# A change to a kernel

A Trainium2 kernel in Tile. Each change is traced through the code before it is run; then its result is given, and at the end why.

## The inputs

From the reference program:

~~~python
D_MODEL = 1024
BATCH = 1
SEQ = 2048
DEPTH = 2
GRID_W = 64
CTX_LEN = 256
HEAD_DIM = 64
MIX_WIDTH = D_MODEL
GROUP_WIDTH = MIX_WIDTH // 2
N_Q_HEADS = GROUP_WIDTH // HEAD_DIM
N_KV_HEADS = N_Q_HEADS // 4
KV_WIDTH = N_KV_HEADS * HEAD_DIM
HYENA_WIDTH = GROUP_WIDTH
HYENA_ORDER = 2
HYENA_SHORT_CONV = 3
HYENA_EMB = 33
HYENA_HIDDEN = 64
HYENA_DECAY_TARGET = 1e-2
HYENA_SHORT_DECAY_PCT = 0.3
HYENA_LONG_DECAY_PCT = 1.5
Q_BLOCK = 128
WINDOW = 128
NA_ROWS = 8
NA_COLS = 16
ROPE_THETA = 10000.0
EPS = 1e-6
NEG_INF = -1e30
N_EVEN = (DEPTH + 1) // 2
N_ODD = DEPTH // 2
EVEN_SPLITS = (GROUP_WIDTH, KV_WIDTH, KV_WIDTH, (HYENA_ORDER + 1) * HYENA_WIDTH, GROUP_WIDTH, HYENA_WIDTH)
ODD_SPLITS = (GROUP_WIDTH, KV_WIDTH, KV_WIDTH, GROUP_WIDTH, GROUP_WIDTH, GROUP_WIDTH, GROUP_WIDTH, GROUP_WIDTH)
IN_WIDTH = sum(EVEN_SPLITS)
kernel_name = "hybrid_flow_backbone"
_drawn_inputs = setup_inputs
def setup_inputs(seed: int = 0) -> dict:
    key = jax.random.key(seed)
    keys = iter(jax.random.split(key, 32))
    def nrm(shape, std):
        return std * jax.random.normal(next(keys), shape, jnp.float32)
    n_filter_out = HYENA_ORDER * 2 * HYENA_WIDTH
    n_hy_in = (HYENA_ORDER + 1) * HYENA_WIDTH
    return {
        'x': nrm((BATCH, SEQ, D_MODEL), 1.0),
        'c': nrm((BATCH, D_MODEL), 1.0),
        'ctx': nrm((BATCH, CTX_LEN, D_MODEL), 1.0),
        'c_ctx': nrm((D_MODEL,), 1.0),
        'norm_g': 1.0 + nrm((DEPTH, D_MODEL), 0.1),
        'w_ada': nrm((DEPTH, D_MODEL, 3 * D_MODEL), D_MODEL ** -0.5),
        'b_ada': nrm((DEPTH, 3 * D_MODEL), 0.01),
        'w_in': nrm((DEPTH, D_MODEL, IN_WIDTH), D_MODEL ** -0.5),
        'w_out': nrm((DEPTH, MIX_WIDTH, D_MODEL), MIX_WIDTH ** -0.5),
        'glob_q_norm': 1.0 + nrm((N_EVEN, HEAD_DIM), 0.1),
        'glob_k_norm': 1.0 + nrm((N_EVEN, HEAD_DIM), 0.1),
        'hy_conv_w': nrm((N_EVEN, HYENA_SHORT_CONV, n_hy_in), HYENA_SHORT_CONV ** -0.5),
        'hy_conv_b': nrm((N_EVEN, n_hy_in), 0.01),
        'hy_w1': nrm((N_EVEN, HYENA_EMB, HYENA_HIDDEN), HYENA_EMB ** -0.5),
        'hy_b1': nrm((N_EVEN, HYENA_HIDDEN), 0.01),
        'hy_w2': nrm((N_EVEN, HYENA_HIDDEN, HYENA_HIDDEN), HYENA_HIDDEN ** -0.5),
        'hy_b2': nrm((N_EVEN, HYENA_HIDDEN), 0.01),
        'hy_freq': 1.0 + nrm((N_EVEN, HYENA_HIDDEN), 0.1),
        'hy_w3': nrm((N_EVEN, HYENA_HIDDEN, n_filter_out), HYENA_HIDDEN ** -0.5),
        'hy_skip': nrm((N_EVEN, HYENA_ORDER, HYENA_WIDTH), 0.5),
        'win_q_norm': 1.0 + nrm((N_ODD, HEAD_DIM), 0.1),
        'win_k_norm': 1.0 + nrm((N_ODD, HEAD_DIM), 0.1),
        'win_sink': nrm((N_ODD, N_Q_HEADS), 0.5),
        'nat_q_norm': 1.0 + nrm((N_ODD, HEAD_DIM), 0.1),
        'nat_k_norm': 1.0 + nrm((N_ODD, HEAD_DIM), 0.1),
        'nat_rpb': nrm((N_ODD, N_Q_HEADS, 2 * NA_ROWS - 1, 2 * NA_COLS - 1), 0.1),
    }
def setup_inputs(seed=0):
    import zlib
    import numpy as np
    out = dict(_drawn_inputs(seed))
    spreads = {}
    factors = {'ctx': 8.0,
     'glob_q_norm': 8.0,
     'glob_k_norm': 8.0,
     'win_q_norm': 8.0,
     'win_k_norm': 21.414,
     'win_sink': 8.0,
     'nat_q_norm': 8.0,
     'nat_k_norm': 8.0,
     'nat_rpb': 200.0}
    for name, (base, spread) in spreads.items():
        noise = np.random.default_rng([zlib.crc32(name.encode()), seed]).standard_normal(out[name].shape)
        drawn = base * np.exp(spread * noise) if base else spread * noise
        out[name] = jnp.asarray(drawn.astype(out[name].dtype))
    for name, factor in factors.items():
        out[name] = (out[name] * factor).astype(out[name].dtype)
    return out
~~~

## The kernel

This version passes the check below. Parts that the changes do not touch are left out, as marked.

~~~python
import math
from contextlib import ExitStack
import numpy as np
import concourse.bass as bass
from concourse import mybir
from concourse.masks import make_identity
F32 = mybir.dt.float32
BF16 = mybir.dt.bfloat16
F32R = mybir.dt.float32r
AF = mybir.ActivationFunctionType
ALU = mybir.AluOpType
AX = mybir.AxisListType
PSUM = bass.MemoryType.PSUM
DRAM = bass.MemoryType.DRAM
P = 128
# ... lines 16 to 29 left out
def kern(ctx, tc, nc, I, C, out):
    cp = ctx.enter_context(tc.tile_pool(name="cp", bufs=1))
    dr = ctx.enter_context(tc.tile_pool(name="dr", bufs=1, space=DRAM))
    V, S, G, T = nc.vector, nc.scalar, nc.gpsimd, nc.tensor
    ident = cp.tile([P, P], F32, tag="ident", name="ident")
    make_identity(nc, ident)
    ones = cp.tile([P, P], F32, tag="ones", name="ones")
# ... lines 37 to 47 left out
    S.activation(th, cc, AF.Tanh, scale=0.5)
    V.scalar_tensor_tensor(out=th, in0=th, scalar=1.0, in1=cc, op0=ALU.add, op1=ALU.mult)
    for j in range(2):
        V.tensor_scalar(out=sil[:, :, j], in0=th[:, j, :], scalar1=0.5, scalar2=None, op0=ALU.mult)
# ... lines 52 to 67 left out
        for kt in range(8):
# ... lines 69 to 75 left out
        pt = ps.tile([P, 4, P], F32, tag=tags[0], name=f"adat_{layer}", bufs=tags[1])
# ... lines 77 to 88 left out
    def rsqrt(sb, y, v, w, tag, bufs=2):
# ... lines 90 to 92 left out
        V.tensor_tensor(out=t, in0=v, in1=y, op=ALU.mult)
        V.tensor_tensor(out=t, in0=t, in1=y, op=ALU.mult)
        V.tensor_scalar(out=t, in0=t, scalar1=-0.5, scalar2=1.5, op0=ALU.mult, op1=ALU.add)
        V.tensor_tensor(out=y, in0=y, in1=t, op=ALU.mult)
    def cmul(sb, Y, pX, pH, real0, nb=2):
        lo, hi = slice(0, 64), slice(64, P)
        X = sb.tile([P, 512], F32, tag="cmX", name="cmX", bufs=nb)
        A = sb.tile([P, 512], F32, tag="cmt", name="cmt", bufs=nb)
        S.copy(A, pX)
        S.copy(X[lo], pX[hi])
        S.copy(X[hi], pX[lo])
        V.tensor_tensor(out=A, in0=pH, in1=A, op=ALU.mult)
        V.tensor_tensor(out=X, in0=pH, in1=X, op=ALU.mult)
        V.tensor_tensor(out=Y[lo], in0=A[lo], in1=A[hi], op=ALU.subtract)
        V.tensor_tensor(out=Y[hi], in0=X[lo], in1=X[hi], op=ALU.add)
        if real0:
            V.tensor_copy(Y[0:1], A[0:1])
            V.tensor_copy(Y[64:65], A[64:65])
    fA = dr.tile([2, 64, 64, 512], F32, tag="fA", name="fA")
# ... lines 112 to 114 left out
    v0 = dr.tile([18, P, P], F32, tag="v0", name="v0")
# ... lines 116 to 118 left out
    zD = dr.tile([16, P, 512], F32, tag="zD", name="zD")
    XA = dr.tile([2, 64, 64, 512], F32, tag="XA", name="XA")
    XC = dr.tile([2, 32, 2, 64, 512], F32, tag="XC", name="XC")
# ... lines 122 to 134 left out
        V.tensor_reduce(out=ss[:, :nh], in_=sq[:, :n].rearrange("p (h d) -> p h d", d=64), axis=AX.X, op=ALU.add)
        V.tensor_scalar(out=ss[:, :nh], in0=ss[:, :nh], scalar1=1.0 / 64, scalar2=EPS, op0=ALU.mult, op1=ALU.add)
# ... lines 137 to 141 left out
        V.tensor_tensor(out=x3, in0=p3, in1=rs[:, :nh].unsqueeze(2).to_broadcast([P, nh, 64]), op=ALU.mult)
# ... lines 143 to 157 left out
        pt = pst.tile([P, 4, P], F32, tag="pt", name=f"pt{tt}", bufs=npt)
# ... lines 159 to 167 left out
        for kt in range(8):
# ... lines 169 to 172 left out
    rings = []
# ... lines 174 to 180 left out
        for kt in range(0, 8, m):
# ... lines 182 to 209 left out
        def gain(self, nm, sc=1.0):
# ... lines 211 to 235 left out
                pt = self.ps.tile([P, 4, P], F32, tag="pt", name="lnpt", bufs=self.npt)
# ... lines 237 to 275 left out
            def f(ps, tt):
                vt = self.rg.tile([P, 512], F32, tag="bo", name="vt", bufs=3)
                S.copy(vt, ps)
                nc.sync.dma_start(dst[tt], vt)
# ... lines 280 to 282 left out
            def f(ps, tt):
                qk_evac(self.sb, self.ps, ps[:, 0:128], 2, tt, dk[:, :, tt * P:(tt + 1) * P], (self.rp, gr), self.npt, self.r0)
                vt = self.sb.tile([P, P], F32, tag="vt", name="vt", bufs=2)
                S.copy(vt, ps[:, 128:256])
                nc.sync.dma_start(dv[tt], vt)
            return f
    def finish_y(sb, y, ft, t0, n, yT=yT, tags=("yhi", "ylo"), bufs=2, eng=None):
        hi = sb.tile([P, 512], F32R, tag=tags[0], name="yhi", bufs=bufs)
        lo = sb.tile([P, 512], F32R, tag=tags[1], name="ylo", bufs=bufs)
        S.copy(hi[:, :n], y)
        (eng or V).tensor_tensor(out=lo[:, :n], in0=y, in1=hi[:, :n].bitcast(F32), op=ALU.subtract)
        nc.sync.dma_start(yT[0, ft, :, t0:t0 + n], hi[:, :n].bitcast(F32))
        nc.sync.dma_start(yT[1, ft, :, t0:t0 + n], lo[:, :n].bitcast(F32))
    half = [slice(0, 64), slice(64, P)]
# ... lines 297 to 302 left out
        return sb.tile([P, 512], F32, tag="s", name=nm, bufs=SC)
# ... lines 304 to 306 left out
        V.tensor_scalar(out=a, in0=ps, scalar1=b, scalar2=fr, op0=ALU.add, op1=ALU.mult)
        V.tensor_scalar(out=k, in0=a, scalar1=1.0 / PI2, scalar2=MAGIC, op0=ALU.mult, op1=ALU.add)
        V.tensor_scalar(out=k, in0=k, scalar1=MAGIC, scalar2=None, op0=ALU.subtract)
        for c in (PIA, PIB):
            V.scalar_tensor_tensor(out=a, in0=k, scalar=-c, in1=a, op0=ALU.mult, op1=ALU.add)
        V.tensor_scalar(out=a, in0=a, scalar1=3.1415925, scalar2=-3.1415925, op0=ALU.min, op1=ALU.max)
# ... lines 313 to 315 left out
    def filter_loads(sb, ztiles):
        zf, ld = {}, []
        D = dict(zf=zf)
        def add(nm, t, *pairs):
            D[nm] = t
            ld.extend((lambda d=d, x=x: nc.sync.dma_start(d, x)) for d, x in pairs)
# ... lines 322 to 350 left out
        ld.append(lambda t=t: nc.sync.dma_start(t, C['dftAf']))
        return D, ld
    rc = [cp.tile([P, 2, 4], F32, tag=f"rc{i}", name=f"rc{i}") for i in range(2)]
    def filters(sb, ps, D):
        zf, w1, pc, w2, dl, dscc, w3, dsc, dA = (D[k] for k in ("zf", "w1", "pc", "w2", "dl", "dscc", "w3", "dsc", "dA"))
# ... lines 356 to 386 left out
        def taps(nq, mm, dcol, behind, ctxt):
# ... lines 388 to 390 left out
            for q in list(range(1, nq)) + [0]:
                dec = scr(sb, "dec")
                S.activation(dec, dl, AF.Exp, scale=dcol[:, q:q + 1])
                for o in range(2):
# ... lines 395 to 408 left out
                    if wait:
                        wait.pop()()
                    if q:
                        wait.append(late)
            if wait:
                wait.pop()()
# ... lines 415 to 450 left out
        def stage_a(o, q, st):
            pA = ps.tile([P, 512], F32, tag="x", name="pA", bufs=3)
            for i, (x, y) in enumerate(three):
                T.matmul(pA, (dAh, dAl)[x], st[y], start=(i == 0), stop=(i == 2))
            ev = scr(sb, "fev")
            cnt[0] += 1
            if cnt[0] % 2:
                V.tensor_copy(ev, pA)
            else:
                S.copy(ev, pA)
            nc.sync.dma_start(fA[o, 2 * q:2 * q + 2].rearrange("j c d -> (j c) d"), ev)
# ... lines 462 to 473 left out
        V.tensor_scalar(out=w[:, 8:12, :], in0=w[:, 8:12, :], scalar1=0.5, scalar2=None, op0=ALU.mult)
# ... lines 475 to 480 left out
        V.scalar_tensor_tensor(out=prm, in0=nat(u[:, 0:n]), scalar=w[:, k, 0:1], in1=prm, op0=ALU.mult, op1=ALU.add)
        V.scalar_tensor_tensor(out=prm, in0=nat(u[:, 2:n + 2]), scalar=w[:, k, 2:3], in1=prm, op0=ALU.mult, op1=ALU.add)
    def quarters(dst, even, odd):
        V.tensor_tensor(out=dst[:, 0], in0=even[:, 0], in1=even[:, 1], op=ALU.add)
        V.tensor_tensor(out=dst[:, 1], in0=even[:, 0], in1=even[:, 1], op=ALU.subtract)
        return [[dst[:, 0]], [dst[:, 1]], [odd[:, 0], odd[:, 1]], [odd[:, 0], odd[:, 1]]]
    def ctx_hyena(sb, ps):
        w = conv_weights(1)
        zc = sb.tile([P, 3, 2, 512], F32, tag="zc", name="zc")
        for part in range(3):
# ... lines 491 to 496 left out
            for t in range(2):
                pt = ps.tile([P, 4, P], F32, tag="x", name="ptc", bufs=3)
# ... lines 499 to 502 left out
        for o in range(2):
            Y = sb.tile([P, 4, 512], F32, tag="Yc", name="Yc", bufs=1)
# ... lines 505 to 510 left out
            hs, xs = quarters(tpc[:, 2:4], even, odd), quarters(sb.tile([P, 2, 512], F32, tag="te", name="xe", bufs=1), src, src)
            for m in range(4):
                dF = sb.tile([P, 2, P], F32, tag="dF", name="dF", bufs=2)
                nc.sync.dma_start(dF, C['dftF'][:, :, m * P:(m + 1) * P])
                pX = ps.tile([P, 512], F32, tag="x", name="pX", bufs=3)
                for kt, x in enumerate(xs[m]):
                    T.matmul(pX, dF[:, kt, :], x, start=(kt == 0), stop=(kt == len(xs[m]) - 1))
                pH = ps.tile([P, 512], F32, tag="x", name="pH", bufs=3)
# ... lines 519 to 521 left out
            zn = zc[:, 0]
# ... lines 523 to 530 left out
        for ct in range(4):
            pt = ps.tile([P, 4, P], F32, tag="x", name="pty", bufs=3)
            for t in range(2):
                T.transpose(pt[:, t, :], src[:, t, ct * P:(ct + 1) * P], ident)
            gt = sb.tile([P, 256], F32, tag="ucx", name="gt", bufs=2)
            nc.sync.dma_start(gt, g0[4 + ct, :, 2048:2304])
            y = sb.tile([P, 256], F32, tag="ucc", name="yc", bufs=5)
            V.tensor_tensor(out=y, in0=pt.rearrange("p a b -> p (a b)")[:, :256], in1=gt, op=ALU.mult)
            finish_y(sb, y, 4 + ct, 2048, 256, tags=("cmX", "cmt"), bufs=1)
    def first_stage(sb):
        dA = sb.tile([P, P], F32, tag="dA", name="dA")
        nc.sync.dma_start(dA, C['dftA'])
        hi = sb.tile([P, P], F32R, tag="dAh", name="dAh")
        lo = sb.tile([P, P], F32R, tag="dAl", name="dAl")
        S.copy(hi, dA)
        V.tensor_tensor(out=lo, in0=dA, in1=hi.bitcast(F32), op=ALU.subtract)
# ... lines 547 to 555 stand in the diff
        w = convw[0] = conv_weights(0)
        dA = first_stage(sb)[0]
        for part, ch in [(p, h) for p in range(2) for h in range(2)]:
            ucs = []
            for ct in (2 * ch, 2 * ch + 1):
                k = part * 4 + ct
                uc = sb.tile([P, 64, 32], F32, tag="uc", name="uc", bufs=4)
# ... lines 563 to 577 left out
            for g in range(0, 16, 2):
                if part == 0:
                    pt = pool2.tile([P, 2, 256], F32, tag="pt", name="ptz", bufs=2)
                else:
                    pt = ps.tile([P, 2, 256], F32, tag="x", name="ptz", bufs=3)
                for i in range(2):
                    for j in range(2):
                        T.transpose(pt[:, i, P * j:P * j + P], ucs[j][:, (g + i) * P:(g + i + 1) * P], ident)
                if part == 1:
                    if g % 4 == 0:
                        zt = etile().rearrange("p (g c) -> p g c", c=256)
                    S.copy(zt[:, g % 4:g % 4 + 2, :], pt)
                    if g % 4:
                        nc.sync.dma_start(zD[g - 2:g + 2, :, cs].rearrange("g p c -> p g c"), zt)
                    continue
                zt = [ztile(g // 2 % 2).rearrange("p (g c) -> p g c", c=256) for _ in range(2)]
                stack(zt, pt)
                ev = etile().rearrange("p (h g c) -> p h g c", h=2, c=256)
                for h in range(2):
                    pA = ps.tile([P, 2, 256], F32, tag="x", name="hpA", bufs=3)
# ... lines 598 to 635 stand in the diff
            for j in (0, 2):
                if j == 0:
                    V.scalar_tensor_tensor(out=y, in0=u[:, j:j + 512], scalar=w[:, k, j:j + 1], in1=y, op0=ALU.mult, op1=ALU.add)
                else:
                    t = sb.tile([P, 512], F32, tag="hzn", name="hx2", bufs=2)
# ... lines 641 to 695 stand in the diff
        def load_k(h):
            G.memset(K2[h][64:65].bitcast(F32), 1.0)
            for s in range(2):
                nc.sync.dma_start(K1[h][64 * s:64 * s + 64].bitcast(F32), qk0[8 + h, 0:64, :])
            nc.sync.dma_start(K2[h][0:64].bitcast(F32), qk0[8 + h, 64:128, :])
        CH = [(c, min(512, 2304 - c)) for c in range(0, 2304, 512)]
        def load_q(qb, hp):
            q1 = sb.tile([P, 2, 512], F32R, tag="Q1", name="Q1", bufs=3)
            q2 = sb.tile([65, 2, 512], F32R, tag="Q2", name="Q2", bufs=3)
            src = qk0[2 * hp:2 * hp + 2, :, qb * 512:qb * 512 + 512].rearrange("h p t -> p h t")
            nc.sync.dma_start(q1.bitcast(F32), src)
            nc.sync.dma_start(q2[0:64].bitcast(F32), src[0:64])
            mx = sb.tile([P, 8, 5], F32, tag="mx", name="mx", bufs=3)
            return q1, q2, mx
        def max_unit(hp, q, i):
            q1, q2, mx = q
# ... lines 712 to 806 stand in the diff
            if i + 1 < n:
                units[i + 1][0]()
            if 0 <= i < n:
                if units[i][1] is not None:
                    units[i][1]()
            if 0 <= i - 2 < n and units[i - 2][2] is not None:
                units[i - 2][2]()
    def gqa(A, load_q, k1, k2, vt, blocks, vblocks, mask, sink, G_, Y_):
        c0 = min(b[0] for b in blocks)
        nk = sum(b[2] for b in blocks)
        D = {}
        def scores(u):
            if u == 0:
                D["q"] = load_q()
                D["p"] = [A.p([P, 4, nk]) for _ in range(2)]
                D["den"] = A.sb.tile([P, 8], F32, tag="gden", name="gden", bufs=3)
                D["mx"] = A.sb.tile([P, 8], F32, tag="gmx", name="gmx", bufs=2)
            q1, q2 = D["q"]
            mx, den = D["mx"], D["den"]
# ... lines 826 to 848 left out
        def values():
            po = A.o("go")
            nv = len(vblocks)
            for i, kt in enumerate(vblocks):
                pT = []
                for kv in range(2):
                    pt = A.t("gpt")
                    for g in range(4):
                        T.transpose(pt[:, g, :], D["p"][kv][:, g, i * P:(i + 1) * P], ident)
                    t = A.pT("gpT")
                    (V.tensor_copy if kv and i % 2 == 0 else S.copy)(t, pt)
                    pT.append(t)
                for kv in range(2):
                    T.matmul(po[64 * kv:64 * kv + 64], vt[:, kt, kv * 64:kv * 64 + 64], pT[kv], start=(i == 0), stop=(i == nv - 1))
            D["po"] = po
            attn_norm(A, D)
# ... lines 865 to 874 left out
        gt = A.gt("ggt")
        for sl, g, _ in parts:
# ... lines 877 to 881 left out
        V.scalar_tensor_tensor(out=gt, in0=pr, scalar=0.5, in1=gt, op0=ALU.mult, op1=ALU.mult)
        y = D["o"]
        G.tensor_tensor(out=y, in0=y, in1=gt, op=ALU.mult)
        hi, lo = A.hl("ahi", F32R), A.hl("alo", F32R)
        S.copy(hi, y)
        G.tensor_tensor(out=lo, in0=y, in1=hi.bitcast(F32), op=ALU.subtract)
        for sl, _, st in parts:
# ... lines 889 to 892 left out
    def ctx_attn(sb, ps):
        q1 = sb.tile([P, 8, 256], F32R, tag="q1", name="cq1")
        nc.sync.dma_start(q1.bitcast(F32), qk0[0:8, :, 2048:2304].rearrange("h p t -> p h t"))
        q2 = sb.tile([P, 4, 256], F32R, tag="q2", name="cq2")
        k1 = sb.tile([P, 2, 256], F32R, tag="k1", name="ck1")
        k2 = sb.tile([P, 256], F32R, tag="k2", name="ck2")
# ... lines 899 to 903 left out
        vt = sb.tile([P, 2, P], F32, tag="v", name="cv")
        nc.sync.dma_start(vt, v0[16:18].rearrange("t p d -> p t d"))
        A = K()
        A.sb = sb
# ... lines 908 to 913 left out
        units = []
# ... lines 915 to 924 left out
    L, Rt = dict(side="left"), dict(side="right")
    stW, stS, stG, stH = ExitStack(), ExitStack(), ExitStack(), ExitStack()
# ... lines 927 to 929 left out
    with stS as st:
        sb = st.enter_context(tc.tile_pool(name="s0", bufs=1, **L))
        ps = st.enter_context(tc.tile_pool(name="s0p", bufs=1, space=PSUM, **L))
# ... lines 933 to 943 left out
        def ln0(g, xs=None):
# ... lines 945 to 1028 left out
        with ExitStack() as s2:
            fs = s2.enter_context(tc.tile_pool(name="lc", bufs=1))
            latent_conv(fs, xp, ps, lambda i: (sb, fs)[i].tile([P, 512], F32R, tag="lnh", name="zst", bufs=2),
                        lambda: sb.tile([P, 1024], F32, tag="lnx", name="zev", bufs=6))
        gates((0,))
        kvq()
    HB = 2
    hy = stH.enter_context(tc.tile_pool(name="hy", bufs=1, **L))
    hyp = stH.enter_context(tc.tile_pool(name="hyp", bufs=1, space=PSUM, **L))
    gates((1,))
# ... lines 1039 to 1062 stand in the diff
        for cd, t0, n, off in GRP[g]:
            tiles += [(16 if cd else t0 // P) + i for i in range(n // P)]
        def rows(t, tt):
# ... lines 1066 to 1071 stand in the diff
            if g == 0 and i == 0:
                gate_half(gl[:, c], mm("pg"), 0, 0, b)
            ty = [xo.tile([P, 8, P], F32R, tag=f"oy{s}", name=f"oy{s}", bufs=2) for s in range(2)]
            for s in range(2):
                nc.sync.dma_start(ty[s].bitcast(F32), yT[s, :, :, tt * P:(tt + 1) * P].rearrange("f p t -> p f t"))
            gate = gl[:, c]
            if tt == 16:
                w_out["gc"] = rg.tile([P, 512], F32, tag="bo", name="gc", bufs=3)
# ... lines 1080 to 1082 left out
            if xs is None:
                x = rg.tile([P, 512], F32, tag="bo", name="oh", bufs=3)
                nc.sync.dma_start(x, rows(I['x'][0], tt)[:, c])
            else:
                if len(xs) == i:
                    xt = xo.tile([P, 1024], F32, tag="lnx", name="ox", bufs=6)
# ... lines 1089 to 1096 left out
            po = mm("pso")
# ... lines 1098 to 1104 left out
    def residual(g, xs):
        i = 0
        for b in GRP[g]:
            nt = b[2] // P
            Proj.stats(pl, b, xs[i:i + nt])
            i += nt
    def window_keys():
        wm = aw.tile([P, 1152], F32, tag="wm", name="wm")
        nc.sync.dma_start(wm, C['wmask'])
        sk = aw.tile([P, 8], F32, tag="sk", name="sk")
        nc.sync.dma_start(sk, bcast_rows(I['win_sink'][0], P))
        V.tensor_scalar(out=sk, in0=sk, scalar1=-1.0, scalar2=None, op0=ALU.mult)
        wk1 = aw.tile([P, 2, 2304], F32R, tag="wk1", name="wk1")
        wk2 = aw.tile([P, 2304], F32R, tag="wk2", name="wk2")
        wvt = aw.tile([P, 18, P], F32, tag="wv", name="wv")
        for s in range(2):
            r = slice(64 * s, 64 * s + 64)
            nc.sync.dma_start(wk1[r].bitcast(F32), qk1[8:10, 0:64].rearrange("h p t -> p h t"))
# ... lines 1123 to 1137 stand in the diff
    mms = [(rgp, "pa", 1), (rgp, "pb", 1)]
    hT1 = stT.enter_context(tc.tile_pool(name="hT1", bufs=1, **Rt))
    ps = stT.enter_context(tc.tile_pool(name="ips1", bufs=1, space=PSUM, **Rt))
    s1 = stC.enter_context(tc.tile_pool(name="s1", bufs=1, **Rt))
    mms.append((ps, "mm", 3))
    pj = Proj(1, rg, hT1, s1, xo, ps, 3, mms)
    pj.mm = mm1
    rings.append((hT1, "x", 3))
    for g in range(3):
        if g:
            xs = []
            w_out.clear()
            for j in out_jobs(g, (0,) if g == 1 else (0, 1), xs, (1,) if g == 1 else ()):
                j(mm1)
            residual(g, xs)
# ... lines 1153 to 1155 left out
        if g == 2:
            stX.close()
            aw = stA.enter_context(tc.tile_pool(name="aw", bufs=1, **L))
# ... lines 1159 to 1170 left out
    with ExitStack() as st:
        sb = st.enter_context(tc.tile_pool(name="at1", bufs=1, **Rt))
        ps = st.enter_context(tc.tile_pool(name="ats1", bufs=1, space=PSUM, **Rt))
        A = K()
        A.sb = sb
# ... lines 1176 to 1191 left out
        A.pT, A.pN, A.ao, A.gt, A.hl, A.q2 = small("whia", 4), small("wloa", 4), small("bo", 3), small("wraw", WR), small("whib", 4), small("wlob", 4)
        def window(qt):
            tok = slice(qt * P, qt * P + P)
            def load_q():
                q1 = aw.tile([P, 8, P], F32R, tag="wq1", name="wq1", bufs=2)
                nc.sync.dma_start(q1.bitcast(F32), qk1[0:8, :, tok].rearrange("h p t -> p h t"))
                q2 = A.q2("wq2", F32R)
                for s in range(2):
                    nc.sync.dma_start(q2[64 * s:64 * s + 64].bitcast(F32), qk1[4 * s:4 * s + 4, 0:64, tok].rearrange("h p t -> p h t"))
                return q1, q2
# ... lines 1202 to 1206 left out
        nm = sb.tile([P, 23 * 64], F32, tag="nm", name="nmask")
# ... lines 1208 to 1234 left out
        def nat_block(hp, qb):
            D = {}
# ... lines 1237 to 1287 left out
            def values(j):
                if j == 0:
                    D["po"] = A.o("no")
                po, kts, vt = D["po"], D[2 * j][1], heads[hp][3]
                for i0 in range(0, len(kts), 4):
                    ks = kts[i0:i0 + 4]
                    full = [i for i, (c, n, kt) in enumerate(ks) if n == P]
                    a, b = full[0], full[-1] + 1
                    pTs = []
                    for h in range(2):
                        p = D[2 * j + h][0]
                        pt = A.t("npt")
                        pT = A.pN("npT")
                        for i, (c, n, kt) in enumerate(ks):
                            T.transpose(pt[:n, i, :], p[:, c:c + n], ident)
                        (V.tensor_copy if h == 1 else S.copy)(pT[:, a:b, :], pt[:, a:b, :])
                        for i, (c, n, kt) in enumerate(ks):
                            if n < P:
                                V.tensor_copy(pT[0:64, i, :], pt[0:64, i, :])
                        pTs.append(pT)
                    for i, (c, n, kt) in enumerate(ks):
                        for h in range(2):
                            T.matmul(po[64 * h:64 * h + 64, j, :], vt[:n, kt, 64 * h:64 * h + 64], pTs[h][:n, i, :],
                                     start=(i0 + i == 0), stop=(i0 + i == len(kts) - 1), skip_group_check=True)
                if j == 3:
                    attn_norm(A, D)
# ... lines 1314 to 1318 left out
        def out_pool():
            stA.close()
            return stO.enter_context(tc.tile_pool(name="op1", bufs=1, **L))
        O = {}
        def prepare():
            O["sb"] = op = out_pool()
            O["gl"] = op.tile([P, 1024], F32, tag="gl", name="gl")
# ... lines 1326 to 1330 left out
        units = []
# ... lines 1332 to 1368 left out
def make_consts():
# ... lines 1370 to 1403 left out
    A = np.zeros((2, 2, 32, 2, 64))
# ... lines 1405 to 1444 left out
    D = np.zeros((2, 64, 2, 32))
# ... lines 1446 to 1472 left out
    I = np.zeros((4, 2, 64, 256))
# ... lines 1474 to 1483 left out
def kernel(**inputs):
# ... lines 1485 to 1489 left out
    for name in _INS:
        a = np.ascontiguousarray(inputs[name])
        arrays[f"in_{name}_dram"] = a
        I[name] = nc.dram_tensor(f"in_{name}_dram", a.shape, mybir.dt.from_np(a.dtype), kind="ExternalInput").ap()
# ... lines 1494 to 1501 left out
~~~

## The check

Each version is built for the chip and then run in the instruction-level simulator with its race detector on. The run must end, and the outputs must be finite and agree with the reference within bounds. A version can fail by a data race, a semaphore race, a deadlock, NaN or inf, wrong values, a read of memory that it has not written, or a refusal by the build. The simulator fills memory that was never written with NaN and refuses most reads of bytes that still belong to an earlier tile. Tile gives a tile its slot at its first write; tiles of one tag take their slots in the order in which the code first writes them, while other ready work may be reordered; a deadlock over slots is found when the kernel is built.

## Change 1, to the kernel above

~~~diff
--- before.py
+++ after.py
@@ -547,9 +547,10 @@
         def f(ps, z, h):
             T.matmul(ps, hi, z[h], start=True, stop=False)
             T.matmul(ps, lo[half[h]], z[h][half[h]], start=False, stop=True)
-        def f2(ps, z, h):
+        def f2(pss, z):
             for i, (x, y) in enumerate(((0, 0), (0, 1), (1, 0))):
-                T.matmul(ps, (hi, lo)[x][half[h]], z[y][half[h]], start=(i == 0), stop=(i == 2))
+                for h in range(2):
+                    T.matmul(pss[h], (hi, lo)[x][half[h]], z[y][half[h]], start=(i == 0), stop=(i == 2))
         return f, f2
     convw = [None]
     def latent_conv(sb, ps, pool2, ztile, etile):
@@ -598,38 +599,35 @@
                     dA(pA, zt, h)
                     (S.copy if h else V.tensor_copy)(ev[:, h], pA)
                     nc.sync.dma_start(XA[0].rearrange("(g h j) r d -> h (j r) g d", h=2, j=2)[h, :, g:g + 2, cs], ev[:, h])
-    def hyena_long(sb, ps):
+    def hyena_steps(sb, ps):
         dA = first_stage(sb)[1]
         dD = sb.tile([P, 64], F32, tag="hdD", name="hdD")
         nc.sync.dma_start(dD, C['dftD'])
+        yb = sb.tile([P, 4, 2048], F32, tag="yb", name="yb")
+        D = {}
+        def bank(nm):
+            return ps.tile([P, 512], F32, tag="h", name=nm, bufs=HB)
         def stage_a(o, g, z):
             zt = [sb.tile([P, 512], F32R, tag="hst", name="hst", bufs=2) for _ in range(2)]
             S.copy(zt[0], z)
             V.tensor_tensor(out=zt[1], in0=z, in1=zt[0].bitcast(F32), op=ALU.subtract)
+            pA = [bank("hpA") for _ in range(2)]
+            dA(pA, zt)
             for h in range(2):
-                pA = ps.tile([P, 512], F32, tag="h", name="hpA", bufs=HB)
-                dA(pA, zt, h)
-                ev = sb.tile([P, 512], F32, tag="hev", name="hev", bufs=3)
-                S.copy(ev, pA)
+                ev = sb.tile([P, 512], F32, tag="hev", name="hev", bufs=2)
+                S.copy(ev, pA[h])
                 n2 = 4 * g + 2 * h
                 nc.sync.dma_start(XA[o, n2:n2 + 2].rearrange("j c d -> (j c) d"), ev)
-        yb = sb.tile([P, 4, 2048], F32, tag="yb", name="yb")
-        def inv(o, k2, dc, Y):
-            pC = ps.tile([P, 512], F32, tag="h", name="hpC", bufs=HB)
-            T.matmul(pC, dc, Y, start=True, stop=True)
-            ev = sb.tile([P, 512], F32, tag="hev", name="hevc", bufs=3)
-            S.copy(ev, pC)
-            nc.sync.dma_start(XC[o, k2].rearrange("r n c -> (r n) c"), ev)
         def last_gate(ct, b):
             w, k, t0 = convw[0], 8 + ct, 512 * b
-            u = sb.tile([P, 514], F32, tag="hdi", name="hu", bufs=2)
+            u = sb.tile([P, 514], F32, tag="hdi", name="hu", bufs=4)
             lo, hi = max(t0 - 1, 0), min(t0 + 513, 2048)
             if b == 0:
                 G.memset(u[:, 0:1], 0.0)
             if b == 3:
                 G.memset(u[:, 513:514], 0.0)
             nc.sync.dma_start(u[:, lo - t0 + 1:hi - t0 + 1], u0[k, :, lo:hi])
-            gt = sb.tile([P, 512], F32, tag="hz", name="hgt", bufs=3)
+            gt = sb.tile([P, 512], F32, tag="hz", name="hgt", bufs=2)
             nc.sync.dma_start(gt, g0[4 + ct, :, t0:t0 + 512])
             y = yb[:, ct, t0:t0 + 512]
             S.activation(y, u[:, 1:513], AF.Identity, bias=w[:, k, 3:4], scale=w[:, k, 1:2])
@@ -641,55 +639,84 @@
                     S.activation(t, u[:, j:j + 512], AF.Copy, scale=w[:, k, j:j + 1])
                     G.tensor_tensor(out=y, in0=y, in1=t, op=ALU.add)
             G.tensor_tensor(out=y, in0=y, in1=gt, op=ALU.mult)
+        def load_k(o, k2):
+            if k2 % 4 == 0:
+                D["dB", o, k2 // 4] = dB = sb.tile([P, 4, P], F32, tag="hdB", name="hdB", bufs=2)
+                nc.sync.dma_start(dB, C['dftB'][:, k2:k2 + 4, :])
+                D["dC", o, k2 // 4] = dC = sb.tile([P, 4, P], F32, tag="hdC", name="hdC", bufs=2)
+                nc.sync.dma_start(dC, C['dftC'][:, k2:k2 + 4, :])
+            xb = sb.tile([P, 512], F32, tag="hxb", name="hxb", bufs=3)
+            nc.sync.dma_start(xb, XA[o, :, 2 * k2:2 * k2 + 2, :].rearrange("n r c -> r n c"))
+            fb = sb.tile([P, 512], F32, tag="hfb", name="hfb", bufs=3)
+            nc.sync.dma_start(fb, fA[o, :, 2 * k2:2 * k2 + 2, :].rearrange("n r c -> r n c"))
+            D["in", o, k2] = xb, fb
+        def inv(o, k2):
+            pC = bank("hpC")
+            T.matmul(pC, D["dC", o, k2 // 4][:, k2 % 4, :], D.pop(("Y", o, k2)), start=True, stop=True)
+            ev = sb.tile([P, 512], F32, tag="hev", name="hevc", bufs=2)
+            S.copy(ev, pC)
+            nc.sync.dma_start(XC[o, k2].rearrange("r n c -> (r n) c"), ev)
+        def forward(o, k2):
+            xb, fb = D.pop(("in", o, k2))
+            dB = D["dB", o, k2 // 4][:, k2 % 4, :]
+            pX = bank("hpX")
+            T.matmul(pX, dB, xb, start=True, stop=True)
+            pH = bank("hpH")
+            T.matmul(pH, dB, fb, start=True, stop=True)
+            D["Y", o, k2] = Y = sb.tile([P, 512], F32, tag="hY", name="hY", bufs=2)
+            cmul(sb, Y, pX, pH, k2 == 0, 1)
+            if o == 0 and k2 % 2:
+                last_gate(*divmod(k2 // 2, 4))
+        def load_g(o, g):
+            if o == 0:
+                xt = sb.tile([P, 512], F32, tag="hz", name="hx", bufs=2)
+                nc.sync.dma_start(xt, zD[g])
+                D["xt", g] = xt
+            dis = []
+            for h in range(2):
+                n2 = 4 * g + 2 * h
+                di = sb.tile([P, 514], F32, tag="hdi", name="hdi", bufs=4)[:, :512]
+                nc.sync.dma_start(di, XC[o, :, :, n2:n2 + 2, :].rearrange("k r n c -> n (k r) c"))
+                dis.append(di)
+            D["di", o, g] = dis
+        def last(o, g):
+            D["pD", o, g] = pD = bank("hpD")
+            for h, di in enumerate(D.pop(("di", o, g))):
+                T.matmul(pD[64 * h:64 * h + 64, :], dD, di, start=True, stop=True)
+            zn = sb.tile([P, 512], F32, tag="hzn", name="hzn", bufs=2)
+            if o == 0:
+                V.tensor_tensor(out=zn, in0=pD, in1=D.pop(("xt", g)), op=ALU.mult)
+            else:
+                (S.copy if g % 2 else V.tensor_copy)(zn, pD)
+            D["zn", o, g] = zn
+        def after(o, g):
+            zn = D.pop(("zn", o, g))
+            if o == 0:
+                stage_a(1, g, zn)
+            else:
+                pt = ps.tile([P, 4, P], F32, tag="h", name="hpt", bufs=HB)
+                for ct in range(4):
+                    T.transpose(pt[:, ct, :], zn[:, ct * P:(ct + 1) * P], ident)
+                yv = yb.rearrange("p c (n g j) -> p g c j n", g=16, j=4)[:, g]
+                V.tensor_tensor(out=yv, in0=pt.rearrange("p c (j n) -> p c j n", j=4), in1=yv, op=ALU.mult)
+        def finish():
+            for ct in range(4):
+                for b in range(4):
+                    finish_y(sb, yb[:, ct, b * 512:b * 512 + 512], 4 + ct, b * 512, 512, tags=("hev", "hev"), bufs=2, eng=(G, V)[(b + ct) % 2])
+        steps = []
         for o in range(2):
-            late = None
             for k2 in range(32):
-                if o == 0 and k2 % 2:
-                    last_gate(*divmod(k2 // 2, 4))
-                if k2 % 4 == 0:
-                    dB = sb.tile([P, 4, P], F32, tag="hdB", name="hdB", bufs=2)
-                    nc.sync.dma_start(dB, C['dftB'][:, k2:k2 + 4, :])
-                    dC = sb.tile([P, 4, P], F32, tag="hdC", name="hdC", bufs=2)
-                    nc.sync.dma_start(dC, C['dftC'][:, k2:k2 + 4, :])
-                xb = sb.tile([P, 512], F32, tag="hxb", name="hxb", bufs=2)
-                nc.sync.dma_start(xb, XA[o, :, 2 * k2:2 * k2 + 2, :].rearrange("n r c -> r n c"))
-                fb = sb.tile([P, 512], F32, tag="hfb", name="hfb", bufs=2)
-                nc.sync.dma_start(fb, fA[o, :, 2 * k2:2 * k2 + 2, :].rearrange("n r c -> r n c"))
-                pX = ps.tile([P, 512], F32, tag="h", name="hpX", bufs=HB)
-                T.matmul(pX, dB[:, k2 % 4, :], xb, start=True, stop=True)
-                pH = ps.tile([P, 512], F32, tag="h", name="hpH", bufs=HB)
-                T.matmul(pH, dB[:, k2 % 4, :], fb, start=True, stop=True)
-                Y = sb.tile([P, 512], F32, tag="hY", name="hY", bufs=2)
-                cmul(sb, Y, pX, pH, k2 == 0)
-                if late is not None:
-                    inv(o, *late)
-                late = (k2, dC[:, k2 % 4, :], Y)
-            inv(o, *late)
+                early = [] if k2 == 0 else [lambda o=o, k2=k2: inv(o, k2 - 1)]
+                steps.append([[lambda o=o, k2=k2: load_k(o, k2)], early + [lambda o=o, k2=k2: forward(o, k2)], []])
+            steps.append([[], [lambda o=o: inv(o, 31)], []])
+            steps.append([[], [], []])
             for g in range(16):
-                if o == 0:
-                    xt = sb.tile([P, 512], F32, tag="hz", name="hx", bufs=3)
-                    nc.sync.dma_start(xt, zD[g])
-                pD = ps.tile([P, 512], F32, tag="h", name="hpD", bufs=HB)
-                for h in range(2):
-                    n2 = 4 * g + 2 * h
-                    di = sb.tile([P, 514], F32, tag="hdi", name="hdi", bufs=2)[:, :512]
-                    nc.sync.dma_start(di, XC[o, :, :, n2:n2 + 2, :].rearrange("k r n c -> n (k r) c"))
-                    T.matmul(pD[64 * h:64 * h + 64, :], dD, di, start=True, stop=True)
-                zn = sb.tile([P, 512], F32, tag="hzn", name="hzn", bufs=2)
-                if o == 0:
-                    V.tensor_tensor(out=zn, in0=pD, in1=xt, op=ALU.mult)
-                    stage_a(1, g, zn)
-                else:
-                    (S.copy if g % 2 else V.tensor_copy)(zn, pD)
-                    pt = ps.tile([P, 4, P], F32, tag="h", name="hpt", bufs=HB)
-                    for ct in range(4):
-                        T.transpose(pt[:, ct, :], zn[:, ct * P:(ct + 1) * P], ident)
-                    yv = yb.rearrange("p c (n g j) -> p g c j n", g=16, j=4)[:, g]
-                    V.tensor_tensor(out=yv, in0=pt.rearrange("p c (j n) -> p c j n", j=4), in1=yv, op=ALU.mult)
-        for ct in range(4):
-            for b in range(4):
-                finish_y(sb, yb[:, ct, b * 512:b * 512 + 512], 4 + ct, b * 512, 512, tags=("hev", "hev"), bufs=3, eng=(G, V)[(b + ct) % 2])
-    def glob_attn(sb, ps, ps2, fill):
+                early = [] if g == 0 else [lambda o=o, g=g: after(o, g - 1)]
+                steps.append([[lambda o=o, g=g: load_g(o, g)], early, [lambda o=o, g=g: last(o, g)]])
+            steps.append([[], [lambda o=o: after(o, 15)], []])
+            steps.append([[], [finish] if o else [], []])
+        return steps
+    def glob_attn(sb, ps, hooks):
         K1 = [sb.tile([P, 2304], F32R, tag=f"K1{h}", name="K1") for h in range(2)]
         K2 = [sb.tile([65, 2304], F32R, tag=f"K2{h}", name="K2") for h in range(2)]
         vt = sb.tile([P, 18, P], F32, tag="V", name="V")
@@ -712,95 +739,119 @@
             u, c = divmod(i, 5)
             h, qt = divmod(u, 4)
             c0, n = CH[c]
-            pm = ps.tile([P, 512], F32, tag="m", name="pm", bufs=3)
+            pm = ps.tile([P, 512], F32, tag="m", name="pm", bufs=2)
             T.matmul(pm[:, :n], q1[:, h, qt * P:(qt + 1) * P], K1[hp // 2][:, c0:c0 + n], start=True, stop=True)
             V.tensor_reduce(out=mx[:, u, c:c + 1], in_=pm[:, :n], axis=AX.X, op=ALU.max)
         def max_fin(q):
             q1, q2, mx = q
             nm = sb.tile([P, 8], F32, tag="nm", name="nm", bufs=2)
             V.tensor_reduce(out=nm, in_=mx, axis=AX.X, op=ALU.max, negate=True)
-            pm = ps.tile([P, 512], F32, tag="m", name="pmt", bufs=3)
+            pm = ps.tile([P, 512], F32, tag="m", name="pmt", bufs=2)
             T.transpose(pm[0:8, 0:P], nm, ident)
             mr = sb.tile([8, P], F32R, tag="mr", name="mr", bufs=2)
             V.tensor_copy(mr, pm[0:8, 0:P])
             for h in range(2):
                 nc.sync.dma_start(q2[64:65, h, :].bitcast(F32), mr[4 * h:4 * h + 4, :].bitcast(F32))
-        def key_unit(n, hp, q, kt, po, acc):
-            q1, q2, mx = q
-            kv = hp // 2
-            p = sb.tile([P, 2, 512], F32, tag="Pt", name="Pt", bufs=3)
-            for h in range(2):
-                if n >= 12 and kt % 2:
-                    s = ps2.tile([P, 512], F32, tag="s2", name="pS", bufs=2)
-                else:
-                    s = ps.tile([P, 512], F32, tag="s", name="pS", bufs=2)
-                T.matmul(s, K1[kv][:, kt * P:(kt + 1) * P], q1[:, h, :], start=True, stop=False)
-                T.matmul(s, K2[kv][:, kt * P:(kt + 1) * P], q2[:, h, :], start=False, stop=True)
-                S.activation(p[:, h, :], s, AF.Exp)
-            for h in range(2):
-                T.matmul(po[64 * h:64 * h + 64, :], vt[:, kt, kv * 64:kv * 64 + 64], p[:, h, :], start=(kt == 0), stop=(kt == 17))
-            e = int(kt % 3 != 0)
+        units = [(qb, hp) for qb in range(4) for hp in range(4)]
+        qs = [load_q(*units[0])]
+        load_k(0)
+        steps = [0]
+        def max_step():
+            u, k = divmod(steps[0], 41)
+            if u >= 16:
+                return
+            steps[0] += 1
+            if k == 0 and u:
+                qs.append(load_q(*units[u]))
+            if k < 40:
+                max_unit(units[u][1], qs[u], k)
+            else:
+                max_fin(qs[u])
+            if u == 0 and k in (5, 10, 15):
+                t = (K1[1], K2[1][0:64], vt[:, 0, :])[k // 5 - 1]
+                V.tensor_copy(t[:, 0:1], qs[0][2][0:t.shape[0], k // 5 - 1, 0:1])
+                if k == 15:
+                    nc.sync.dma_start(vt, v0.rearrange("t p d -> p t d"))
+                    load_k(1)
+        def scores(n, kt, h, pt):
+            q1, q2, _ = qs[n]
+            kv = units[n][1] // 2
+            s = ps.tile([P, 512], F32, tag="s", name="pS", bufs=3)
+            T.matmul(s, K1[kv][:, kt * P:(kt + 1) * P], q1[:, h, :], start=True, stop=False)
+            T.matmul(s, K2[kv][:, kt * P:(kt + 1) * P], q2[:, h, :], start=False, stop=True)
+            S.activation(pt[:, h, :], s, AF.Exp)
+        def add(acc, kt, p):
+            e = int(kt % 6 != 0)
             if acc[e] is None:
                 acc[e] = sb.tile([P, 2, 512], F32, tag=f"pacc{e}", name=f"pacc{e}", bufs=1 + e)
                 (G if e else V).tensor_copy(acc[e], p)
             else:
                 (G if e else V).tensor_tensor(out=acc[e], in0=acc[e], in1=p, op=ALU.add)
-        def finish(n, unit, yo, acc):
-            qb, hp = unit
+            if kt == 17:
+                G.tensor_tensor(out=acc[1], in0=acc[0], in1=acc[1], op=ALU.add)
+        def values(n, kt, p, po):
+            kv = units[n][1] // 2
+            for h in range(2):
+                T.matmul(po[64 * h:64 * h + 64, :], vt[:, kt, kv * 64:kv * 64 + 64], p[:, h, :], start=(kt == 0), stop=(kt == 17))
+        def finish(n, yo, acc):
+            qb, hp = units[n]
             gt = sb.tile([P, 512], F32, tag="agt", name="agt", bufs=1)
             nc.sync.dma_start(gt, g0[hp, :, qb * 512:qb * 512 + 512])
-            pd = ps.tile([P, 512], F32, tag="s", name="pd", bufs=2) if n < 10 else ps2.tile([P, 512], F32, tag="s2", name="pd", bufs=2)
+            pd = ps.tile([P, 512], F32, tag="m", name="pd", bufs=2)
             for h in range(2):
-                for i, a in enumerate(acc):
-                    T.matmul(pd[64 * h:64 * h + 64, :], ones[:, 0:64], a[:, h, :], start=(i == 0), stop=(i == len(acc) - 1))
+                T.matmul(pd[64 * h:64 * h + 64, :], ones[:, 0:64], acc[:, h, :], start=True, stop=True)
             rec = sb.tile([P, 512], F32, tag="rec", name="rec", bufs=1)
             V.reciprocal(rec, pd)
             V.tensor_tensor(out=rec, in0=rec, in1=gt, op=ALU.mult)
-            y = sb.tile([P, 512], F32, tag="ya", name="ya", bufs=1)
-            V.scalar_tensor_tensor(out=y, in0=yo, scalar=0.5, in1=rec, op0=ALU.mult, op1=ALU.mult)
-            finish_y(sb, y, hp, qb * 512, 512)
-        units = [(qb, hp) for qb in range(4) for hp in range(4)]
-        qs = [load_q(*units[0])]
-        load_k(0)
-        done = [0, 0]
-        def load_rest():
-            for t in (K1[1], K2[1][0:64], vt[:, 0, :]):
-                V.tensor_copy(t[:, 0:1], qs[0][2][0:t.shape[0], done[1] // 5 - 1, 0:1])
-            nc.sync.dma_start(vt, v0.rearrange("t p d -> p t d"))
-            load_k(1)
-        def max_step():
-            u, k = done
-            if k == 0 and u:
-                qs.append(load_q(*units[u]))
-            max_unit(units[u][1], qs[u], k)
-            done[1] += 1
-            if u == 0 and done[1] == 5:
-                load_rest()
-            if done[1] == 40:
-                max_fin(qs[u])
-                done[:] = u + 1, 0
-        while done[0] < 1:
+            V.scalar_tensor_tensor(out=yo, in0=yo, scalar=0.5, in1=rec, op0=ALU.mult, op1=ALU.mult)
+            finish_y(sb, yo, hp, qb * 512, 512, bufs=1)
+        batches = [(n, kt) for n in range(16) for kt in range(0, 18, 2)]
+        nb = len(batches)
+        acc, po, ended, last = {}, {}, {}, None
+        total = 16 * 41
+        def upto(b, share):
+            due = min(total, int(41 + 14 + (b + share) * 41 / 9))
+            while steps[0] < due:
+                max_step()
+        while steps[0] < 41:
             max_step()
-        for n, (qb, hp) in enumerate(units):
-            q = qs[n]
-            po = ps.tile([P, 512], F32, tag="o", name="po", bufs=1)
-            acc = [None, None]
-            for kt in range(18):
-                key_unit(n, hp, q, kt, po, acc)
-                if n and kt == 1:
-                    finish(n, units[n - 1], *prev)
-                if (n, kt) in fill:
-                    fill[n, kt](lambda nm: ps.tile([P, 512], F32, tag="m", name=nm, bufs=3))
-                for _ in range(3):
-                    if done[0] < min(n + 3, 16):
-                        max_step()
-            yo = sb.tile([P, 512], F32, tag="yo", name="yo", bufs=1)
-            S.copy(yo, po)
-            if n < 15:
-                G.tensor_tensor(out=acc[1], in0=acc[0], in1=acc[1], op=ALU.add)
-                acc = acc[1:]
-            prev = (yo, acc)
-        finish(16, units[15], *prev)
+        for b in range(nb + 3):
+            first, early, late = hooks(b)
+            for f in first:
+                f()
+            ptiles = []
+            if b < nb:
+                n, kt = batches[b]
+                if kt == 0:
+                    acc[n] = [None, None]
+                for i in range(2):
+                    p = sb.tile([P, 2, 512], F32, tag="Pt", name="Pt", bufs=PB)
+                    ptiles.append(p)
+                    for h in range(2):
+                        scores(n, kt + i, h, p)
+                        upto(b, (2 * i + h + 1) / 4)
+                        if early:
+                            early.pop(0)()
+            for f in early:
+                f()
+            if last is not None:
+                m, ks, tiles = last
+                if ks == 0:
+                    po[m] = ps.tile([P, 512], F32, tag="o", name="po", bufs=1)
+                for i in range(2):
+                    values(m, ks + i, tiles[i], po[m])
+                if ks == 16:
+                    yo = sb.tile([P, 512], F32, tag="yo", name="yo", bufs=2)
+                    S.copy(yo, po.pop(m))
+                    ended[b + 2] = m, yo
+            if b in ended:
+                m, yo = ended.pop(b)
+                finish(m, yo, acc.pop(m)[1])
+            for f in late:
+                f()
+            for i, p in enumerate(ptiles):
+                add(acc[n], kt + i, p)
+            last = (n, kt, ptiles) if b < nb else None
     def run(units):
         n = len(units)
         for i in range(-1, n + 2):
@@ -1039,24 +1090,26 @@
     stW.close()
     ga = stG.enter_context(tc.tile_pool(name="ga", bufs=1, **Rt))
     gap = stG.enter_context(tc.tile_pool(name="gap", bufs=1, space=PSUM, **Rt))
-    hyena_long(hy, hyp)
-    stH.close()
+    hsteps = hyena_steps(hy, hyp)
     def gate_half(gr, pg, layer, cd, j):
         r = 32 * j + cd
         T.matmul(pg, ident[0:64, r:r + 1].to_broadcast([64, P]), modM[layer], start=True, stop=True)
         V.tensor_copy(gr, pg)
     stR, stX, stT, stC, stA = (ExitStack() for _ in range(5))
-    gap2 = stG.enter_context(tc.tile_pool(name="gap2", bufs=1, space=PSUM, **L))
-    rg = stR.enter_context(tc.tile_pool(name="rg", bufs=1, **L))
-    xo = stX.enter_context(tc.tile_pool(name="xo", bufs=1, **L))
-    rings[:] = [(rg, "a", 4), (rg, "b", 4)]
+    O0 = {}
+    def out_pools():
+        stH.close()
+        O0["ps"] = stG.enter_context(tc.tile_pool(name="gap2", bufs=1, space=PSUM, **L))
+        O0["rg"] = stR.enter_context(tc.tile_pool(name="rg", bufs=1, **L))
+        O0["xo"] = stX.enter_context(tc.tile_pool(name="xo", bufs=1, **L))
+        rings[:] = [(O0["rg"], "a", 4), (O0["rg"], "b", 4)]
+        O0["gl"] = O0["xo"].tile([P, 1024], F32, tag="gl", name="gl")
     cnt = [0]
     def mm1(nm):
         slots = [m for m in mms for _ in range(m[2])]
         cnt[0] += 1
         pool, tag, n = slots[cnt[0] % len(slots)]
         return pool.tile([P, 512], F32, tag=tag, name=nm, bufs=n)
-    gl = xo.tile([P, 1024], F32, tag="gl", name="gl")
     w_out = {}
     def out_jobs(g, halves, xs=None, early=()):
         tiles = []
@@ -1066,6 +1119,7 @@
             return t[tt * P:(tt + 1) * P, :]
         def job(b, i, tt, mm):
             c = slice(512 * b, 512 * b + 512)
+            rg, xo, gl = O0["rg"], O0["xo"], O0["gl"]
             if i == 0 and w_out.get("b") != b:
                 w_out["b"] = b
                 w_out["w"] = load_w(I['w_out'][0][:, c], 512)
@@ -1123,15 +1177,28 @@
             nc.sync.dma_start(wk2[r].bitcast(F32), qk1[8 + s, 64:P])
         nc.sync.dma_start(wvt, v1w.rearrange("t p d -> p t d"))
         return wm, sk, wk1, wk2, wvt
+    xs = []
+    jobs = out_jobs(0, (0, 1), xs) + out_jobs(1, (1,))
+    NH = len(hsteps)
+    def hooks(b):
+        if b < NH:
+            first = [f for s in (hsteps[:3] if b == 0 else hsteps[b + 2:b + 3]) for f in s[0]]
+            return first, hsteps[b][1], hsteps[b][2]
+        if b == NH:
+            out_pools()
+        elif b >= NH + 3 and jobs:
+            j = jobs.pop(0)
+            return [], [lambda: j(lambda nm: O0["ps"].tile([P, 512], F32, tag="s2", name=nm, bufs=2))], []
+        return [], [], []
+    HB, PB = 2, 4
+    with tc.manual_schedule(engines={mybir.EngineType.PE}):
+        glob_attn(ga, gap, hooks)
+    for j in jobs:
+        j(lambda nm: O0["ps"].tile([P, 512], F32, tag="s2", name=nm, bufs=2))
+    rg, xo = O0["rg"], O0["xo"]
     pl = K()
     pl.lp = xo
     pl.junk = xo, "lnj"
-    xs = []
-    jobs = out_jobs(0, (0, 1), xs) + out_jobs(1, (1,))
-    at = [(n, kt) for n in range(10, 13) for kt in (4, 13)] + [(13, 9), (14, 9), (14, 14), (15, 1), (15, 5), (15, 9), (15, 13)]
-    glob_attn(ga, gap, gap2, dict(zip(at, jobs)))
-    for j in jobs[len(at):]:
-        j(lambda nm: gap.tile([P, 512], F32, tag="s", name=nm, bufs=2))
     residual(0, xs)
     stG.close()
     rgp = stR.enter_context(tc.tile_pool(name="rgp", bufs=1, space=PSUM, **L))
~~~

### Trace

1. The hunks, in order.
- `f2(pss, z)`: three products now run over both halves into two banks `pss[0..1]`.
- `hyena_long` becomes `hyena_steps`: tags `hst`, `hev` (2), `hdi` (4), `hz` (2), `hzn` (2), `hxb`/`hfb` (3), `hdB`/`hdC` (2), `hY` (2), PSUM tag `h` (HB = 2); DRAM tiles XA, XC, fA, zD; closures kept in `steps`.
- `glob_attn(sb, ps, hooks)`: PSUM `m` 2, `s` 3, `o` 1; `Pt` with PB = 4; `pacc0`/`pacc1`; `yo` 2; batches of two key tiles.
- `out_pools` opens gap2, rg and xo late; jobs read `O0`.
- `hooks(b)` feeds hyena loads, work and jobs; PE is put under `manual_schedule`.

2. PSUM room. gap holds 2 + 3 + 1 = 6 banks and hyp holds 2, giving 8, and the Trainium skill's PSUM page gives 8 banks per partition. `out_pools` closes stH before opening gap2, whose `s2` has two. The total is unchanged at the swap.

3. `f2`. Each half has its own bank from `bank("hpA")`, and each sees start at i = 0 and stop at i = 2. Interleaving two groups is harmless because a zero region is one bank, and these are two tiles in two banks. `ev` then copies `pA[h]`. Closed.

4. Attention tiles. Batch b writes two `Pt` tiles; `values` for them comes in batch b+1 after its scores, and `add` comes at the end of b. Four slots cover b and b-1, and batch b+2 needs the slots of b, whose readers are all earlier on PE. For n = 0, batches are 0..8; `values(0, 16..17)` happens at b = 9, `ended[11]` is set, and `finish(0)` runs at b = 11. `acc[0][1]` received the combined sum at kt = 17 in batch 8. `pacc1` has two buffers and the third is first written at batch 18. The last unit ends at b = 144 and finishes at 146, the last trip of `range(147)`. Closed.

5. Maxima. `upto` reaches 41(u+1) steps when 55 + 41(b+share)/9 does, thus for unit 1 at about b = 6, before batch 9 reads its row 64 of q2. Q1 with three slots: unit 3 loads near b = 15, and unit 0's last score is at batch 8. Closed.

6. Step numbering in `steps`. For o = 0 the k2 steps occupy 0..31, `inv(0, 31)` is at 32, an empty step at 33, `load_g`/`last` for g = 0..15 at 34..49, `after(0, 15)` at 50 and an empty one at 51. o = 1 begins at 52. Total NH = 104.

7. Load distance. `first = ... (hsteps[:3] if b == 0 else hsteps[b + 2:b + 3])`. Batch 0 loads steps 0, 1, 2; batch 1 loads 3; batch b loads step b+2. In `glob_attn` the line `for f in first: f()` runs before any `early` closure of the same batch. Do the loads' sources exist by then?

8. First trips: batch 0 loads `load_k(0, 0..2)`, reading XA[0] and fA, filled before by `latent_conv` and `filters` as far as the printed writes show. `hxb` with three slots holds k2 = 0, 1, 2, and batch 1 takes the slot of k2 = 0 after `forward(0, 0)` was written. The `hdC` group j = 2 is loaded at batch 6 over group 0, last used by `inv(0, 3)` at step 4. Closed.

9. The turn from k2 to g. At b = 32, `first` is the load of step 34, `load_g(0, 0)`. It reads `XC[o, :, :, n2:n2 + 2, :]`, meaning every k from 0 to 31. The writer of XC[0, 31] is `inv(0, 31)`, with `nc.sync.dma_start(XC[o, k2]..., ev)`, and that closure is `hsteps[32][1]`, run in the same batch 32 but as `early`, after `first`. Does Tile order them the right way? Tile derives dependences from the order in which instructions are traced: the load comes first, so the later write must wait for the read. XC[0, 31, :, 0:4, :] is read before anything wrote it; no other printed line writes XC, and its DRAM tile has one buffer. Batch 33 loads g = 1, after the write, so only g = 0 is hit.

10. What follows from it. Both `di` tiles of g = 0 take their rows for k = 31 from bytes that nothing has written. `last(0, 0)` multiplies them by `dD` over all 128 rows, and `stage_a(1, 0, zn)` puts what comes of it into XA[1, 0:4].

11. The second turn. At b = 50 `first` loads step 52, `load_k(1, 0)`, which reads `XA[1, :, 0:2, :]` for all 64 n. XA[1, 60:64] is written by `stage_a(1, 15)` inside `after(0, 15)`, which is `hsteps[50][1]`, again later in the same batch. The same fault occurs. The one empty step at 33 and 51 covers a distance of one, not of two. For o = 1 the turn at step 84, loading step 86 before `inv(1, 31)`, repeats it.

12. Slots at distance two. `load_g(0, 2)` at b = 34 precedes `last(0, 0)`, a `late` closure of that batch, so six `hdi` tiles stand against four slots and three `hz` tiles against two. Is this a cycle? The DMA for g = 2 waits until `last(0, 0)` frees g = 0; that matmul needs only g = 0's tiles, already loaded, and its PE predecessors do not read g = 2. The wait ends, so no deadlock follows. Likewise `inv(0, 31)` waiting for the early read is only a write after a read.

13. PSUM tag `h`. `last` takes one bank, and `zn` reads it before `after` takes two for `stage_a`; `forward` takes two after `inv` freed its one through `S.copy`. Two banks suffice in PE order.

14. Jobs. They start at b = 107, after `out_pools` at 104, and `finish` of the hyena ran at step 103. The `O0` names exist before the first job. Some lines of `job` are left out, but the printed ones bind rg, xo and gl from `O0`.

15. Weighing. The slot waits resolve, and the ordered DRAM accesses give no race. The read in step 9 is certain on every schedule, because the traced order fixes it. The cause is DRAM never written; the simulator fills such bytes with NaN. The expected report is NaN on the way, with an outright unwritten-read complaint as the near alternative.

Verdict before the run: it produces NaN or inf (chance of passing: 4 in 100).

### Result

The version produced NaN or inf.

~~~text
NonfiniteError: XC_87 has 2048 nan elements, 3.125%
~~~

## Trying a fix

Steps 9 and 11 found this fault. XC_87 is the DRAM tile XC seen through the read of `load_g(0, 0)`: 32*2*2*512 = 65536 elements, of which the slice k = 31 is 2*2*512 = 2048, or 3.125%. Both turns need two empty steps each, since loads run two batches ahead and first in their batch.

~~~diff
--- before.py
+++ after.py
@@ -711,4 +711,5 @@
             steps.append([[], [lambda o=o: inv(o, 31)], []])
             steps.append([[], [], []])
+            steps.append([[], [], []])
             for g in range(16):
                 early = [] if g == 0 else [lambda o=o, g=g: after(o, g - 1)]
@@ -716,4 +717,5 @@
             steps.append([[], [lambda o=o: after(o, 15)], []])
             steps.append([[], [finish] if o else [], []])
+            steps.append([[], [], []])
         return steps
     def glob_attn(sb, ps, hooks):
~~~

`inv(0, 31)` stays in batch 32 and `load_g(0, 0)` moves to batch 33. `after(0, 15)` falls in batch 51 and `load_k(1, 0)` in batch 52; the turn in o = 1 shifts likewise. NH becomes 108, so jobs start at batch 111 of 147, and any left over run after the loop. Slot use per step is unchanged. What remains is a fault hidden behind the NaN, in the jobs or the slot order of `hdi` and `hz`. Chance of passing: 80 in 100.

The patched version passed the check.

The run confirms that the patched order passes the check, with the `hdi` and `hz` slots as they were; it was not run on a chip. It cures the fault by two more idle batches for each value of `o`. The last of these, after `finish` for o = 1, orders no load and only puts off `out_pools`; no run tested either hunk alone.

## Why change 1 failed

The rule comes from Tile's dependency tracking: overlapping accesses to a DRAM tile, at least one of them a write, are ordered as the code traces them, so a read traced before its writer makes the write wait. It bears on this case because `hooks(b)` takes loads from `hsteps[b + 2:b + 3]` and `for f in first: f()` precedes every `early` closure. A load must therefore stand at least three steps after its last writer.

Before the change, `inv(o, *late)` stood ahead of the g loop, and each `stage_a(1, g, zn)` ahead of the k2 loop of o = 1. By the code's order, a chip would load whatever stale bytes DRAM held and compute with them.

The trace in hindsight. Step 9 decided it, and the message bears it out.

One step has a false phrase. Step 4 says of the `Pt` slots "whose readers are all earlier on PE"; `add` reads them too, on the Vector and GpSimd engines (`G if e else V`). It is traced at the end of batch b, so the slot still has earlier readers only.

Step 11's second fault, `load_k(1, 0)` ahead of `stage_a(1, 15)`, is real by the code, though no run reported it. The failing version has both at batch 50. In the patched version that load is step 54, issued at batch 52, after `after(0, 15)` at 51.

The patched version keeps the slot counts of step 12, builds and runs to the end, which settles that doubt for the build and simulator.

To carry over. When loads are hoisted a fixed number of steps ahead through a DRAM tile, check at each phase turn that the last writer's step is traced before the hoisted load, counting the order inside one batch as well.
